# A change to a kernel

A Trainium2 kernel in Tile. Each change is traced through the code before it is run; then its result is given, and at the end why.

## The inputs

From the reference program:

~~~python
D_MODEL = 2048
BATCH = 1
SEQ = 512
DEPTH = 1
MLA_HEADS = 8
MLA_Q_RANK = 512
MLA_KV_RANK = 256
MLA_NOPE_DIM = 128
MLA_ROPE_DIM = 64
MLA_QK_DIM = MLA_NOPE_DIM + MLA_ROPE_DIM
MLA_V_DIM = 128
MLA_WIDTH = MLA_HEADS * MLA_V_DIM
ROPE_THETA = 10000.0
Q_BLOCK = 128
NEG_INF = -1e30
GLA_HEADS = 4
GLA_VALUE_DIM = D_MODEL // 2
GLA_KEY_DIM = GLA_VALUE_DIM // 2
GLA_HEAD_K = GLA_KEY_DIM // GLA_HEADS
GLA_HEAD_V = GLA_VALUE_DIM // GLA_HEADS
GLA_GATE_RANK = 16
GLA_GATE_TAU = 16.0
GLA_CHUNK = 64
MIX_WIDTH = MLA_WIDTH + GLA_VALUE_DIM
IN_SPLITS = (MLA_Q_RANK, MLA_KV_RANK, MLA_ROPE_DIM,
             GLA_KEY_DIM, GLA_KEY_DIM, GLA_VALUE_DIM, GLA_GATE_RANK, GLA_VALUE_DIM)
IN_COLS = sum(IN_SPLITS)
D_FF = -(-8 * D_MODEL // (3 * 256)) * 256
N_MOD = 6
RMS_EPS = 1e-6
kernel_name = "hybrid_mla_gla_sandwich_adaln_block"
_drawn_inputs = setup_inputs
def setup_inputs(seed: int = 0) -> dict:
    key = jax.random.key(seed)
    ks = jax.random.split(key, 24)
    f32 = jnp.float32
    L = DEPTH
    def nrm(k, shape, scale):
        return jax.random.normal(k, shape, f32) * scale
    def gain(k, shape):
        return 1.0 + 0.02 * jax.random.normal(k, shape, f32)
    offsets = jax.random.randint(ks[2], (BATCH, 1), 0, 4096, dtype=jnp.int32)
    positions = offsets + jnp.arange(SEQ, dtype=jnp.int32)[None, :]
    return {
        'x': nrm(ks[0], (BATCH, SEQ, D_MODEL), 1.0),
        'c': nrm(ks[1], (BATCH, D_MODEL), 1.0),
        'positions': positions,
        'w_ada': nrm(ks[3], (L, D_MODEL, N_MOD * D_MODEL), D_MODEL ** -0.5),
        'b_ada': nrm(ks[4], (L, N_MOD * D_MODEL), 0.01),
        'g_pre_mix': gain(ks[5], (L, D_MODEL)),
        'g_post_mix': gain(ks[6], (L, D_MODEL)),
        'w_in': nrm(ks[7], (L, D_MODEL, IN_COLS), D_MODEL ** -0.5),
        'g_q': gain(ks[8], (L, MLA_Q_RANK)),
        'w_uq': nrm(ks[9], (L, MLA_Q_RANK, MLA_HEADS * MLA_QK_DIM), MLA_Q_RANK ** -0.5),
        'g_kv': gain(ks[10], (L, MLA_KV_RANK)),
        'w_uk': nrm(ks[11], (L, MLA_KV_RANK, MLA_HEADS * MLA_NOPE_DIM), MLA_KV_RANK ** -0.5),
        'w_uv': nrm(ks[12], (L, MLA_KV_RANK, MLA_HEADS * MLA_V_DIM), MLA_KV_RANK ** -0.5),
        'w_gate_up': nrm(ks[13], (L, GLA_GATE_RANK, GLA_KEY_DIM), GLA_GATE_RANK ** -0.5),
        'b_gate': nrm(ks[14], (L, GLA_KEY_DIM), 0.1),
        'g_gla': gain(ks[15], (L, GLA_HEAD_V)),
        'w_out': nrm(ks[16], (L, MIX_WIDTH, D_MODEL), MIX_WIDTH ** -0.5),
        'g_pre_ffn': gain(ks[17], (L, D_MODEL)),
        'g_post_ffn': gain(ks[18], (L, D_MODEL)),
        'w_ffn_gate': nrm(ks[19], (L, D_MODEL, D_FF), D_MODEL ** -0.5),
        'w_ffn_up': nrm(ks[20], (L, D_MODEL, D_FF), D_MODEL ** -0.5),
        'w_ffn_down': nrm(ks[21], (L, D_FF, D_MODEL), D_FF ** -0.5),
    }
def setup_inputs(seed=0):
    import zlib
    import numpy as np
    out = dict(_drawn_inputs(seed))
    spreads = {}
    factors = {'g_pre_mix': 3.062,
     'g_post_mix': 5.035,
     'g_q': 8.0,
     'g_kv': 8.0,
     'g_gla': 16.941,
     'g_pre_ffn': 13.057,
     'g_post_ffn': 21.781}
    for name, (base, spread) in spreads.items():
        noise = np.random.default_rng([zlib.crc32(name.encode()), seed]).standard_normal(out[name].shape)
        drawn = base * np.exp(spread * noise) if base else spread * noise
        out[name] = __import__('jax').numpy.asarray(drawn.astype(out[name].dtype))
    for name, factor in factors.items():
        out[name] = (out[name] * factor).astype(out[name].dtype)
    return out
~~~

## The kernel

This version passes the check below.

~~~python
import itertools
import math
from contextlib import ExitStack, contextmanager
import numpy as np
import concourse.bass as bass
import concourse.tile as tile
from concourse import mybir
from concourse._compat import with_exitstack
F32 = mybir.dt.float32
F32R = mybir.dt.float32r
I32 = mybir.dt.int32
AF = mybir.ActivationFunctionType
ALU = mybir.AluOpType
AX = mybir.AxisListType
PSUM = bass.MemoryType.PSUM
DRAM = bass.MemoryType.DRAM
P = 128
S = 512
D = 2048
KT = D // P
DFF = 5632
NFC = DFF // 512
NT = S // P
EPS = 1e-6
MAGIC = 12582912.0
N_T2 = 62
BUFS = {"pr": 3, "pT": 2}
ATT_SCALE = 192.0 ** -0.5
GLA_SCALE = 128.0 ** -0.5
INV2PI = []
_rest = 1.0 / (2.0 * math.pi)
for _ in range(4):
    _e = math.floor(math.log2(abs(_rest)))
    _q = 2.0 ** (_e - 11)
    _c = round(_rest / _q) * _q
    INV2PI.append(_c)
    _rest -= _c
C_BADA, C_GPRE, C_GPOST, C_GPREF, C_GPOSTF, C_GQ, C_GKV, C_GGLA = 0, 96, 112, 128, 144, 160, 164, 166
N_COLS = 168
K_ID, K_MASK, K_U, K_PQ, K_PD, K_DD, K_FREQ = 0, 128, 256, 384, 512, 640, 768
N_CST = 769
def shape_constants():
    cst = np.zeros((P, N_CST), np.float32)
    i = np.arange(P)
    row, col = i[:, None], i[None, :]
    cst[:, K_ID:K_ID + P] = row == col
    cst[:, K_MASK:K_MASK + P] = np.where(col <= row, 0.0, -1e30)
    cst[:, K_U:K_U + P] = np.where((row <= col) & (row // 64 == col // 64), 1.0 / 16.0, 0.0)
    cst[:, K_PQ:K_PQ + P] = row == (col ^ 32)
    cst[:, K_PD:K_PD + P] = (row - 64) == ((col % 64) ^ 32)
    cst[:, K_DD:K_DD + P] = (row - 64) == (col % 64)
    freq = np.array([1.0, 0.7498942017555237, 0.5623413324356079, 0.4216965138912201, 0.3162277638912201, 0.23713736236095428, 0.17782793939113617, 0.1333521455526352, 0.10000000149011612, 0.07498941570520401, 0.05623412877321243, 0.04216964915394783, 0.03162277862429619, 0.0237137358635664, 0.017782794311642647, 0.01333521492779255, 0.009999999776482582, 0.007498942315578461, 0.005623413249850273, 0.0042169648222625256, 0.003162277862429619, 0.0023713738191872835, 0.0017782794311642647, 0.0013335214462131262, 0.0010000000474974513, 0.0007498941849917173, 0.000562341301701963, 0.00042169648804701865, 0.0003162277862429619, 0.0002373713848291114, 0.00017782794020604342, 0.0001333521504420787], np.float32)
    cst[:, K_FREQ] = freq[i % 32]
    sel = np.zeros((P, 2, 4, P), np.float32)
    for b in range(4):
        hit = row == 32 * b + col % 32
        sel[:, 0, b] = hit
        sel[:, 1, b] = np.where(hit, np.where(col % 64 < 32, -1.0, 1.0), 0.0)
    return cst, sel.reshape(P, 1024)
@with_exitstack
def block_kernel(ctx, tc, xT, x, c, pos, w_ada, cols, w_g1, w_kqvr, w_uq, w_uk, w_uv, wg17,
                 w_out, w_fg, w_fu, w_fd, cst, sel, out):
    nc = tc.nc
    ep = ctx.enter_context
    cp = ep(tc.tile_pool(name="cp", bufs=1))
    sp = ep(tc.tile_pool(name="sp", bufs=N_T2))
    wp = ep(tc.tile_pool(name="wp", bufs=4))
    sm = ep(tc.tile_pool(name="sm", bufs=8))
    pp = ep(tc.tile_pool(name="pp", bufs=4, space=PSUM))
    dp = ep(tc.tile_pool(name="dp", bufs=1, space=DRAM))
    V, A, T = nc.vector, nc.scalar, nc.tensor
    dma = nc.sync.dma_start
    dma2 = nc.gpsimd.dma_start
    uid = [0]
    last_dve = [None]
    def nm(s):
        uid[0] += 1
        return f"{s}_{uid[0]}"
    @contextmanager
    def in_order():
        n0 = len(nc.cur_bb.bb.instructions)
        yield
        prev = None
        for i in nc.cur_bb.bb.instructions[n0:]:
            if i.engine == mybir.EngineType.PE:
                if prev is not None:
                    tc.add_manual_dep(i, prev.name, mybir.DependencyInfo(
                        mybir.DependencyClass.NoSync, mybir.DependencyReason.DATA), reason="in order")
                prev = i
    def t2(dt=F32, n=512):
        return sp.tile([P, n], dt, tag="t2k", name=nm("t"))
    def bank(g):
        return pp.tile([P, 512], F32, tag="ps" + g, name=nm("ps"), bufs=4)
    def small(n, tag, bufs=8):
        return sm.tile([P, n], F32, tag=tag, name=nm(tag), bufs=bufs)
    crow = [t2() for _ in range(4)]
    for n in range(4):
        dma(out=crow[n][0:1, :], in_=c[:, n * 512:(n + 1) * 512])
    cs = cp.tile([P, N_CST], F32, name="cs")
    dma(out=cs[:, :P], in_=cst[:, :P])
    pc = cp.tile([P, N_COLS], F32, name="pc")
    dma(out=pc, in_=cols)
    xn = []
    for k in range(KT):
        t = t2()
        dma(out=t, in_=xT[k])
        xn.append(t)
    cB = wp.tile([P, D], F32, tag="wr", name="cB")
    ones = cp.tile([P, P], F32, name="ones")
    V.memset(ones, 1.0)
    bias = cp.tile([P, 4], F32, name="bias")
    V.memset(bias[:, 0:1], math.pi / 2)
    V.memset(bias[:, 1:2], 1.0)
    halfpi_b, one_b = bias[:, 0:1], bias[:, 1:2]
    ident = cs[:, K_ID:K_ID + P]
    dmask = cs[:, K_MASK:K_MASK + P]
    U = cs[:, K_U:K_U + P]
    for n in range(4):
        A.activation(crow[n][0:1, :], crow[n][0:1, :], AF.Silu)
    for n in range(4):
        ps = bank("A")
        T.matmul(ps, lhsT=ones[0:1, :], rhs=crow[n][0:1, :], start=True, stop=True)
        V.tensor_copy(out=cB[:, n * 512:(n + 1) * 512], in_=ps)
    def rsqrt(src, n, w=1):
        v, y, b = small(w, "rv"), small(w, "ry"), small(w, "rb")
        V.tensor_scalar(v, src, 1.0 / n, EPS, op0=ALU.mult, op1=ALU.add)
        A.activation(y, v, AF.Sqrt)
        V.reciprocal(y, y)
        V.scalar_tensor_tensor(out=b, in0=v, scalar=-0.5, in1=y, op0=ALU.mult, op1=ALU.mult)
        V.tensor_tensor(out=b, in0=b, in1=y, op=ALU.mult)
        V.scalar_tensor_tensor(out=y, in0=b, scalar=1.5, in1=y, op0=ALU.add, op1=ALU.mult)
        return y
    def token_sums(sqs, n):
        ps = bank("B")
        for t in range(NT):
            for i, sq in enumerate(sqs):
                T.matmul(ps[:, t:t + 1], lhsT=sq[:, t * P:(t + 1) * P], rhs=ones[:, 0:1],
                         start=(i == 0), stop=(i == len(sqs) - 1))
        r = rsqrt(ps[:, 0:NT], n, NT)
        return diagonals([r[:, t:t + 1] for t in range(NT)])
    def diagonals(columns):
        dg = t2()
        for k, col in enumerate(columns):
            last_dve[0] = V.tensor_scalar(dg[:, k * P:(k + 1) * P], ident, col, None, op0=ALU.mult)
        return dg
    def spread(dg, row=None):
        ps = bank("B")
        row = t2() if row is None else row
        T.matmul(ps, lhsT=ones, rhs=dg, start=True, stop=True)
        A.copy(out=row, in_=ps)
        return row
    def token_rows(sqs, n):
        return spread(token_sums(sqs, n))
    def load_split(src, nkt, ncol):
        raw = wp.tile([P, 2048], F32, tag="wr", name=nm("wr"))
        dma(out=raw[:, :nkt * ncol], in_=src)
        per = 1024 // ncol if ncol <= 1024 else 1
        parts = []
        for k0 in range(0, nkt, per):
            n = min(per, nkt - k0) * ncol
            r = raw[:, k0 * ncol:k0 * ncol + n]
            hi = wp.tile([P, 1024], F32R, tag="wh", name=nm("hi"), bufs=8)
            lo = wp.tile([P, 1024], F32R, tag="wh", name=nm("lo"), bufs=8)
            A.copy(out=hi[:, :n], in_=r)
            V.tensor_tensor(out=lo[:, :n], in0=r, in1=hi[:, :n], op=ALU.subtract)
            for k in range(min(per, nkt - k0)):
                parts.append((hi[:, k * ncol:(k + 1) * ncol], lo[:, k * ncol:(k + 1) * ncol]))
        return parts
    def split(src, hi, lo):
        V.tensor_copy(out=hi, in_=src)
        V.tensor_tensor(out=lo, in0=src, in1=hi, op=ALU.subtract)
    def mm3(ps, lh, rh, start, stop):
        (a, b), (c_, d_) = lh, rh
        T.matmul(ps, lhsT=a, rhs=c_, start=start, stop=False)
        T.matmul(ps, lhsT=a, rhs=d_, start=False, stop=False)
        T.matmul(ps, lhsT=b, rhs=c_, start=False, stop=stop)
    def cut(pair, a, n):
        return pair[0][:, a:a + n], pair[1][:, a:a + n]
    adac = cp.tile([P, 96], F32, name="adac")
    def ada(j):
        raw = wp.tile([P, 2048], F32, tag="wr", name=nm("wr"))
        dma(out=raw, in_=w_ada[j])
        V.tensor_tensor_reduce(out=raw, in0=raw, in1=cB, scale=1.0, scalar=0.0,
                               op0=ALU.mult, op1=ALU.add, accum_out=adac[:, j:j + 1])
    b1 = cp.tile([P, 32], F32, name="b1")
    V.tensor_scalar(b1[:, 0:16], pc[:, 16:32], 1.0, None, op0=ALU.add)
    V.tensor_scalar(b1[:, 16:32], pc[:, 64:80], 1.0, None, op0=ALU.add)
    scol = cp.tile([P, 32], F32, name="scol")
    shcol = cp.tile([P, 32], F32, name="shcol")
    ggcol = cp.tile([P, 32], F32, name="ggcol")
    def mod_cols(i, j0, n):
        o, s = 48 * i, slice(16 * i + j0, 16 * i + j0 + n)
        g = pc[:, (C_GPRE, C_GPREF)[i] + j0:(C_GPRE, C_GPREF)[i] + j0 + n]
        V.tensor_tensor(out=scol[:, s], in0=adac[:, o + 16 + j0:o + 16 + j0 + n], in1=b1[:, s], op=ALU.add)
        V.tensor_tensor(out=scol[:, s], in0=scol[:, s], in1=g, op=ALU.mult)
        V.tensor_tensor(out=shcol[:, s], in0=adac[:, o + j0:o + j0 + n], in1=pc[:, o + j0:o + j0 + n], op=ALU.add)
    def gate_rows(i, rows):
        o = 48 * i + 32
        s = slice(16 * i, 16 * i + 16)
        gp = (C_GPOST, C_GPOSTF)[i]
        V.tensor_tensor(out=ggcol[:, s], in0=adac[:, o:o + 16], in1=pc[:, o:o + 16], op=ALU.add)
        V.tensor_tensor(out=ggcol[:, s], in0=ggcol[:, s], in1=pc[:, gp:gp + 16], op=ALU.mult)
        return [spread(diagonals([ggcol[:, 16 * i + 4 * n + k:16 * i + 4 * n + k + 1] for k in range(4)]), rows[n])
                for n in range(4)]
    part = [None] * 4
    for k in range(KT):
        sq = t2()
        A.activation(sq, xn[k], AF.Square)
        if k < 4:
            part[k] = sq
        else:
            V.tensor_tensor(out=part[k % 4], in0=part[k % 4], in1=sq, op=ALU.add)
    V.tensor_tensor(out=part[0], in0=part[0], in1=part[1], op=ALU.add)
    V.tensor_tensor(out=part[2], in0=part[2], in1=part[3], op=ALU.add)
    V.tensor_tensor(out=part[0], in0=part[0], in1=part[2], op=ALU.add)
    rs = token_rows([part[0]], D)
    behind = last_dve[0]
    for k in range(KT):
        nc.gpsimd.tensor_tensor(out=xn[k], in0=xn[k], in1=rs, op=ALU.mult)
    hT = []
    def modulate(k):
        ada(16 + k)
        ada(k)
        mod_cols(0, k, 1)
        h, hi, lo = t2(), t2(F32R), t2(F32R)
        A.activation(hi, xn[k], AF.Identity, scale=scol[:, k:k + 1], bias=shcol[:, k:k + 1])
        A.activation(h, xn[k], AF.Identity, scale=scol[:, k:k + 1], bias=shcol[:, k:k + 1])
        V.tensor_tensor(out=lo, in0=h, in1=hi, op=ALU.subtract)
        hT.append((hi, lo))
    def evict(pss):
        res = []
        for i, ps in enumerate(pss):
            t = t2()
            (A.copy if i % 2 else V.tensor_copy)(out=t, in_=ps)
            res.append(t)
        return res
    def spill(tiles, name):
        res = []
        for t in tiles:
            d = dp.tile([P, 512], F32, name=nm(name))
            dma2(out=d, in_=t)
            res.append(d)
        return res
    def fetch(d):
        t = t2()
        dma2(out=t, in_=d)
        return t
    def g1_sweep(k0, k1, ahead):
        pss = [bank("A") for _ in range(4)] + [bank("B") for _ in range(3)]
        for k in range(k0, k1):
            if k % 2 == 0:
                w = load_split(w_g1[k // 2], 2, 896)
            if len(hT) < min(KT, k + 1 + ahead):
                modulate(len(hT))
            for b in range(7):
                mm3(pss[b], cut(w[k % 2], b * P, P), hT[k], k == k0, k == k1 - 1)
        return pss
    def two_sweep(c0, q0, q1, token_major, ahead):
        pss = [bank("A") for _ in range(4)] + [bank("B") for _ in range(4)]
        for kq in range(q0, q1):
            for half in range(2):
                w = load_split(w_kqvr[c0 + half, kq], 4, 512)
                for k in range(ahead[2 * (kq - q0) + half]):
                    modulate(len(hT))
                for k in range(4):
                    for b in range(4):
                        first, last = kq == q0 and k == 0, kq == q1 - 1 and k == 3
                        if token_major:
                            mm3(pss[4 * half + b], cut(hT[4 * kq + k], b * P, P), w[k], first, last)
                        else:
                            mm3(pss[4 * half + b], cut(w[k], b * P, P), hT[4 * kq + k], first, last)
        return pss
    def add_up(pss, parts):
        for ps, t in zip(pss, parts):
            V.tensor_tensor(out=t, in0=ps, in1=t, op=ALU.add)
    with tc.issue_after(behind.ins):
        modulate(0)
        g1 = evict(g1_sweep(0, 4, 0))
    qk = evict(two_sweep(0, 0, 2, False, (2, 1, 1, 0)))
    vp = evict(two_sweep(2, 0, 2, True, (1, 1, 1, 2)))
    add_up(g1_sweep(4, KT, 8), g1)
    dma2(out=cs[:, P:], in_=cst[:, P:])
    cq, akr = g1[:6], g1[6]
    def split_new(t):
        hi, lo = t2(F32R), t2(F32R)
        split(t, hi, lo)
        return hi, lo
    def lowrank(tiles, n, g0):
        sqs = [t2() for _ in tiles]
        for t, sq in zip(tiles, sqs):
            A.activation(sq, t, AF.Square)
        r = token_rows(sqs, n)
        for i, t in enumerate(tiles):
            V.scalar_tensor_tensor(out=t, in0=t, scalar=pc[:, g0 + i:g0 + i + 1], in1=r, op0=ALU.mult, op1=ALU.mult)
    lowrank(cq[4:], 256, C_GKV)
    lowrank(cq[:4], 512, C_GQ)
    selt = wp.tile([P, 2048], F32, tag="wr", name="selt")
    dma2(out=selt[:, :1024], in_=sel)
    pi = t2(I32, P)
    for b in range(4):
        dma2(out=pi[32 * b:32 * b + 32, :], in_=pos[b:b + 1].partition_broadcast(32))
    rt = [t2(F32, P) for _ in range(5)]
    ang, al, tt, fr, acc = rt
    ah = t2(F32R, P)
    V.tensor_copy(out=ang, in_=pi)
    V.tensor_scalar(ang, ang, cs[:, K_FREQ:K_FREQ + 1], None, op0=ALU.mult)
    V.tensor_copy(out=ah, in_=ang)
    V.tensor_tensor(out=al, in0=ang, in1=ah, op=ALU.subtract)
    V.tensor_tensor(out=ang, in0=ang, in1=al, op=ALU.subtract)
    def frac(dst, t):
        V.tensor_scalar(fr, t, MAGIC, None, op0=ALU.add)
        V.scalar_tensor_tensor(out=dst, in0=fr, scalar=-MAGIC, in1=t, op0=ALU.add, op1=ALU.subtract)
    first = True
    for part in (ang, al):
        for ci, cc in enumerate(INV2PI):
            V.tensor_scalar(tt, part, cc, None, op0=ALU.mult)
            frac(tt, tt)
            if ci == 0:
                frac(tt, tt)
                V.tensor_scalar(tt, tt, -1.0, None, op0=ALU.mult)
            if first:
                V.tensor_copy(out=acc, in_=tt)
            else:
                V.tensor_tensor(out=acc, in0=acc, in1=tt, op=ALU.add)
            first = False
    frac(acc, acc)
    V.scalar_tensor_tensor(out=tt, in0=acc, scalar=-1.0, in1=acc, op0=ALU.mult, op1=ALU.max)
    A.activation(al, acc, AF.Sin, scale=6.283185)
    A.activation(ang, tt, AF.Sin, scale=-6.283185, bias=halfpi_b)
    for half in range(2):
        pss = [bank("A") for _ in range(4)]
        for kq in (2, 3):
            w = load_split(w_kqvr[half, kq], 4, 512)
            for k in range(4):
                for b in range(4):
                    mm3(pss[b], cut(w[k], b * P, P), hT[4 * kq + k], kq + k == 2, kq + k == 6)
        add_up(pss, qk[4 * half:4 * half + 4])
    qk = spill(qk, "qk")
    def ada_rest():
        for o in (64, 48, 32):
            for i in range(16):
                ada(o + i)
                if o + i == 63:
                    mod_cols(1, 0, 16)
                yield
        while True:
            yield
    more = ada_rest()
    vd, rd = [], []
    def fill_vr():
        for ci in range(4):
            pss = [bank("A") for _ in range(4)]
            k0 = 2 if ci < 2 else 0
            for kq in range(k0, 4):
                w = load_split(w_kqvr[2 + ci, kq], 4, 512)
                for _ in range(3):
                    next(more)
                for k in range(4):
                    for b in range(4):
                        first, last = kq == k0 and k == 0, kq + k == 6
                        if ci < 2:
                            mm3(pss[b], cut(hT[4 * kq + k], b * P, P), w[k], first, last)
                        else:
                            mm3(pss[b], cut(w[k], b * P, P), hT[4 * kq + k], first, last)
                if kq == 3:
                    if ci < 2:
                        add_up(pss, vp[4 * ci:4 * ci + 4])
                        vd.append(spill(vp[4 * ci:4 * ci + 4], "v"))
                    else:
                        for ps in pss:
                            t = t2()
                            A.activation(t, ps, AF.Silu)
                            rd.extend(spill([t], "r"))
                yield
    mixd = [None] * 16
    og = [[None] * 4 for _ in range(NT)]
    mixm = [None] * 8
    def fill_out():
        todo = [(n, q) for n in range(4) for q in range(2)]
        ahead = load_split(w_out[0, 0], 4, 512)
        for i, (n, q) in enumerate(todo):
            w = ahead
            if i < 7:
                ahead = load_split(w_out[todo[i + 1]], 4, 512)
            for _ in range(1 + q):
                next(more)
            if q == 0:
                pss = [bank("A") for _ in range(NT)]
            for t in range(NT):
                for k in range(4):
                    mm3(pss[t], cut(mixm[4 * q + k], t * P, P), w[k], q + k == 0, q + k == 4)
                if q == 1:
                    o = t2()
                    (A.copy if t % 2 else V.tensor_copy)(out=o, in_=pss[t])
                    og[t][n] = spill([o], "og")[0]
                yield
    fills = fill_vr()
    fill = lambda: next(fills, None)
    tabs = []
    for which, src in ((0, ang), (1, al)):
        ps = bank("B")
        for b in range(4):
            T.matmul(ps[:, b * P:(b + 1) * P], lhsT=selt[:, which * 512 + b * P:which * 512 + (b + 1) * P],
                     rhs=src, start=True, stop=True)
        t = t2()
        A.copy(out=t, in_=ps)
        tabs.append(t)
    cosT, sinT = tabs
    def rope(dst, raw_ps, swp_ps):
        V.tensor_tensor(out=dst, in0=raw_ps, in1=cosT, op=ALU.mult)
        s = t2()
        V.tensor_tensor(out=s, in0=swp_ps, in1=sinT, op=ALU.mult)
        V.tensor_tensor(out=dst, in0=dst, in1=s, op=ALU.add)
    krope = t2()
    ps1, ps2 = bank("B"), bank("B")
    T.matmul(ps1, lhsT=cs[:, K_DD:K_DD + P], rhs=akr, start=True, stop=True)
    T.matmul(ps2, lhsT=cs[:, K_PD:K_PD + P], rhs=akr, start=True, stop=True)
    rope(krope, ps1, ps2)
    a17 = t2()
    V.memset(a17[0:32, :], 1.0)
    V.tensor_copy(out=a17[0:16, :], in_=akr[0:16, :])
    ckv = [split_new(t) for t in cq[4:]]
    cqn = [split_new(t) for t in cq[:4]]
    def v_half(half):
        w = load_split(w_uv[half], 2, 512)
        pss = [bank("B") for _ in range(4)]
        for k in range(2):
            for b in range(4):
                mm3(pss[b], cut(ckv[k], b * P, P), w[k], k == 0, k == 1)
        return evict(pss)
    def mla_proj(p):
        w = load_split(w_uq[p], 4, 384)
        pss = [bank("B") for _ in range(3)]
        for k in range(4):
            for b in range(3):
                mm3(pss[b], cut(w[k], b * P, P), cqn[k], k == 0, k == 3)
        qraw = t2()
        A.copy(out=qraw, in_=pss[2])
        qn = evict(pss[:2])
        sw = bank("B")
        T.matmul(sw, lhsT=cs[:, K_PQ:K_PQ + P], rhs=qraw, start=True, stop=True)
        qr = t2()
        rope(qr, qraw, sw)
        w = load_split(w_uk[p], 2, 256)
        pss = [bank("B") for _ in range(2)]
        for k in range(2):
            for b in range(2):
                mm3(pss[b], cut(w[k], b * P, P), ckv[k], k == 0, k == 1)
        return qn, qr, evict(pss)
    def scores(pj, h, i):
        qn, qr, kn = pj
        hh = h % 2
        rows = slice(64 * hh, 64 * hh + 64)
        W = (i + 1) * P
        qs = slice(i * P, (i + 1) * P)
        sc = bank("B")
        T.matmul(sc[:, :W], lhsT=qn[hh][:, qs], rhs=kn[hh][:, :W], start=True, stop=False)
        T.matmul(sc[:, :W], lhsT=qr[rows, qs], rhs=krope[rows, :W], start=False, stop=True)
        V.tensor_tensor(out=sc[:, qs], in0=sc[:, qs], in1=dmask, op=ALU.add)
        mx = small(1, "mx")
        V.tensor_reduce(out=mx, in_=sc[:, :W], axis=AX.X, op=ALU.max)
        V.tensor_scalar(mx, mx, -ATT_SCALE, None, op0=ALU.mult)
        pr = sm.tile([P, 512], F32, tag="pr", name=nm("pr"), bufs=BUFS["pr"])
        sumc = small(1, "sum")
        A.activation(pr[:, :W], sc[:, :W], AF.Exp, scale=ATT_SCALE, bias=mx, accum_out=sumc)
        rc = small(1, "rc")
        V.reciprocal(rc, sumc)
        V.tensor_scalar(pr[:, :W], pr[:, :W], rc, None, op0=ALU.mult)
        return pr
    heads = {}
    def values(pr, vh, h, i):
        W = (i + 1) * P
        qs = slice(i * P, (i + 1) * P)
        pt = bank("B")
        for j in range(i + 1):
            T.transpose(pt[:, j * P:(j + 1) * P], pr[:, j * P:(j + 1) * P], ident)
        pT = sm.tile([P, 512], F32, tag="pT", name=nm("pT"), bufs=BUFS["pT"])
        A.copy(out=pT[:, :W], in_=pt[:, :W])
        if i == 0:
            heads[h] = bank("B")
        po = heads[h]
        for j in range(i + 1):
            T.matmul(po[:, qs], lhsT=vh[j][:, (h % 4) * P:(h % 4 + 1) * P], rhs=pT[:, j * P:(j + 1) * P],
                     start=(j == 0), stop=(j == i))
        if i == NT - 1:
            o = t2()
            A.copy(out=o, in_=po)
            if h < 6:
                mixd[h] = spill([o], "mix")[0]
            else:
                mixm[h] = split_new(o)
    la, attz, gm = [], [], []
    def gla_gates():
        wg = t2()
        dma2(out=wg[:17, :], in_=wg17)
        gpre, gexp = [], []
        for t in range(NT):
            ps = bank("B")
            T.matmul(ps, lhsT=a17[0:17, t * P:(t + 1) * P], rhs=wg[:17, :], start=True, stop=True)
            g = t2()
            A.copy(out=g, in_=ps)
            gpre.append(g)
            e = t2()
            V.scalar_tensor_tensor(out=e, in0=g, scalar=-1.0, in1=g, op0=ALU.mult, op1=ALU.min)
            gexp.append(e)
        for e in gexp:
            A.activation(e, e, AF.Exp)
        for e in gexp:
            A.activation(e, e, AF.Ln, bias=one_b)
        for g, e in zip(gpre, gexp):
            V.scalar_tensor_tensor(out=g, in0=g, scalar=0.0, in1=e, op0=ALU.min, op1=ALU.subtract)
            la.append(g)
        gm.append(t2(I32))
        for t in range(NT):
            V.tensor_scalar(gm[0][:, t * P:(t + 1) * P], U, 16.0, None, op0=ALU.mult)
        for i in range(2):
            z = t2()
            V.memset(z, 0.0)
            attz.append(z)
    pend = []
    LOOK = 2
    def attend(pj, vh, h, i):
        pend.append((scores(pj, h, i), vh, h, i))
        if len(pend) > LOOK:
            values(*pend.pop(0))
    vg = []
    def gla_head(g):
        q_, k_ = fetch(qk[g]), fetch(qk[4 + g])
        if g % 2 == 0:
            vg[:] = [fetch(d) for d in vd[g // 2]]
        vt = list(vg)
        vo = (g % 2) * 256
        yield
        bc = bank("B")
        for t in range(NT):
            T.matmul(bc[:, t * P:(t + 1) * P], lhsT=la[t][:, g * P:(g + 1) * P], rhs=U, start=True, stop=True)
        e1, e2, e3 = t2(), t2(), t2()
        last = small(8, "last")
        bcv = bc.rearrange("p (n c) -> p n c", c=64)
        V.tensor_copy(out=last, in_=bcv[:, :, 63])
        A.activation(e1, bc, AF.Exp)
        A.activation(e2, bc, AF.Exp, scale=-1.0)
        V.tensor_tensor(out=e3.rearrange("p (n c) -> p n c", c=64), in0=bcv,
                        in1=last.unsqueeze(2).to_broadcast([P, 8, 64]), op=ALU.subtract)
        A.activation(e3, e3, AF.Exp, scale=-1.0)
        dec = small(8, "dec")
        A.activation(dec, last, AF.Exp)
        V.scalar_tensor_tensor(out=e1, in0=q_, scalar=GLA_SCALE, in1=e1, op0=ALU.mult, op1=ALU.mult)
        V.tensor_tensor(out=e2, in0=k_, in1=e2, op=ALU.mult)
        V.tensor_tensor(out=e3, in0=k_, in1=e3, op=ALU.mult)
        yield
        at = bank("B")
        for t in range(NT):
            s = slice(t * P, (t + 1) * P)
            T.matmul(at[:, s], lhsT=e2[:, s], rhs=e1[:, s], start=True, stop=True)
        az = attz[g % 2]
        V.copy_predicated(out=az, mask=gm[0], data=at)
        kd = bank("B")
        for t in range(NT):
            s = slice(t * P, (t + 1) * P)
            T.transpose(kd[:, s], e3[:, s], ident)
        kdT = t2()
        A.copy(out=kdT, in_=kd)
        yield
        st = [t2() for _ in range(4)]
        state = lambda n: st[(n - 1) // 2][:, ((n - 1) % 2) * 256:((n - 1) % 2) * 256 + 256]
        for tp in range(2):
            ds = [bank("B"), bank("B")]
            for t in (2 * tp, 2 * tp + 1):
                for par in range(2):
                    n = 2 * t + par
                    if n == 7:
                        continue
                    T.matmul(ds[par][:, (t % 2) * 256:(t % 2) * 256 + 256],
                             lhsT=kdT[64 * par:64 * par + 64, t * P:(t + 1) * P],
                             rhs=vt[t][64 * par:64 * par + 64, vo:vo + 256], start=True, stop=True)
            for n in range(4 * tp, min(4 * tp + 4, 7)):
                d = ds[n % 2][:, ((n // 2) % 2) * 256:((n // 2) % 2) * 256 + 256]
                if n == 0:
                    V.tensor_copy(out=state(1), in_=d)
                else:
                    V.scalar_tensor_tensor(out=state(n + 1), in0=state(n), scalar=dec[:, n:n + 1], in1=d,
                                           op0=ALU.mult, op1=ALU.add)
            yield
        rg = [fetch(rd[2 * g + b]) for b in range(2)]
        po = [bank("B"), bank("B")]
        sqs = [t2(), t2()]
        for b in range(2):
            vs = slice(vo + b * P, vo + (b + 1) * P)
            for t in range(NT):
                T.matmul(po[b][:, t * P:(t + 1) * P], lhsT=vt[t][:, vs], rhs=az[:, t * P:(t + 1) * P],
                         start=(t == 0), stop=False)
            for n in range(1, 8):
                T.matmul(po[b][:, n * 64:(n + 1) * 64], lhsT=state(n)[:, b * P:(b + 1) * P],
                         rhs=e1[:, n * 64:(n + 1) * 64], start=False, stop=(n == 7))
            A.activation(sqs[b], po[b], AF.Square)
            yield
        dg = token_sums(sqs, 256)
        yield
        r = spread(dg)
        for b in range(2):
            o = t2()
            V.scalar_tensor_tensor(out=o, in0=po[b], scalar=pc[:, C_GGLA + b:C_GGLA + b + 1], in1=r,
                                   op0=ALU.mult, op1=ALU.mult)
            V.tensor_tensor(out=o, in0=o, in1=rg[b], op=ALU.mult)
            mixg[2 * g + b] = o
    mixg = [None] * 8
    gens = [gla_head(g) for g in range(4)]
    for p in range(4):
        if p % 2 == 0:
            vh = v_half(p // 2)
        pj = mla_proj(p)
        for u in range(8):
            attend(pj, vh, 2 * p + u // 4, u % 4)
            if u % 3 == 1:
                fill()
            if p == 3 and u in (0, 3):
                for h in range(u, u + 3):
                    mixm[h] = split_new(fetch(mixd[h]))
            if p == 3 and u == 2:
                gla_gates()
            if p == 3 and u == 5:
                next(gens[0])
                next(gens[0])
    while pend:
        values(*pend.pop(0))
    for _ in fills:
        pass
    chunks = fill_out()
    with in_order():
        for slot in range(19):
            for g in range(4):
                if 0 <= slot - 4 * g < 7:
                    next(gens[g], None)
                    next(chunks)
                if slot == 4 * g - 2:
                    next(gens[g])
                    next(gens[g])
        for _ in chunks:
            pass
    ggm = gate_rows(0, [sm.tile([P, 512], F32, tag=t, name=nm("gg"), bufs=BUFS[t]) for t in ("pr", "pr", "pT", "pT")])
    x1d = [dp.tile([P, D], F32, name=f"x1d{t}") for t in range(NT)]
    mixg = [split_new(o) for o in mixg]
    osum = cp.tile([P, 16], F32, name="osum")
    hT = [(t2(F32R), t2(F32R)) for _ in range(KT)]
    def second_norm(t):
        v = small(1, "v1")
        V.tensor_reduce(out=v, in_=osum[:, 4 * t:4 * t + 4], axis=AX.X, op=ALU.add)
        v = rsqrt(v, D)
        xs = small(4, "xs")
        xt = wp.tile([P, 2048], F32, tag="wr", name=nm("wr"))
        dma(out=xt, in_=x[t])
        for n in range(4):
            xs_ = xt[:, n * 512:(n + 1) * 512]
            V.scalar_tensor_tensor(out=og[t][n], in0=og[t][n], scalar=v, in1=xs_, op0=ALU.mult, op1=ALU.add)
            dma2(out=x1d[t][:, n * 512:(n + 1) * 512], in_=og[t][n])
            A.activation(xs_, og[t][n], AF.Square, accum_out=xs[:, n:n + 1])
        v2 = small(1, "v2")
        V.tensor_reduce(out=v2, in_=xs, axis=AX.X, op=ALU.add)
        v2 = rsqrt(v2, D)
        dg = t2(F32, P)
        V.tensor_scalar(dg, ident, v2, None, op0=ALU.mult)
        for n in range(4):
            ps = bank("B")
            for k in range(4):
                T.matmul(ps[:, k * P:(k + 1) * P], lhsT=og[t][n][:, k * P:(k + 1) * P], rhs=dg, start=True, stop=True)
            h2 = t2()
            for k in range(4):
                kk = 4 * n + k
                A.activation(h2[:, k * P:(k + 1) * P], ps[:, k * P:(k + 1) * P], AF.Identity,
                             scale=scol[:, 16 + kk:17 + kk], bias=shcol[:, 16 + kk:17 + kk])
            for k in range(4):
                hi, lo = hT[4 * n + k]
                h, s = h2[:, k * P:(k + 1) * P], slice(t * P, (t + 1) * P)
                V.tensor_copy(out=hi[:, s], in_=h)
                V.tensor_tensor(out=lo[:, s], in0=h, in1=hi[:, s], op=ALU.subtract)
    for th in range(2):
        toks = (2 * th, 2 * th + 1)
        for n in range(4):
            pss = {t: bank("A") for t in toks}
            for q in range(2):
                w = load_split(w_out[n, 2 + q], 4, 512)
                for k in range(4):
                    for t in toks:
                        mm3(pss[t], cut(mixg[4 * q + k], t * P, P), w[k], q + k == 0, q + k == 4)
            for t in toks:
                o = og[t][n] = fetch(og[t][n])
                V.tensor_tensor(out=o, in0=pss[t], in1=o, op=ALU.add)
                sq = t2()
                A.activation(sq, o, AF.Square, accum_out=osum[:, 4 * t + n:4 * t + n + 1])
                nc.gpsimd.tensor_tensor(out=o, in0=o, in1=ggm[n], op=ALU.mult)
        for t in toks:
            second_norm(t)
    facc = [[None] * 4 for _ in range(NT)]
    def up_group(wsrc, c_, pss, s):
        for kq in range(4):
            w = load_split(wsrc[c_, kq], 4, 512)
            for k in range(4):
                hh = tuple(v[:, s] for v in hT[4 * kq + k])
                for b in range(4):
                    mm3(pss[b][:, s], cut(w[k], b * P, P), hh, kq + k == 0, kq + k == 6)
    def down_group(c_, gu):
        for n in range(4):
            w = load_split(w_fd[c_, n], 4, 512)
            for t in range(NT):
                ps = bank("AB"[t % 2])
                for k in range(4):
                    mm3(ps, cut(gu[k], t * P, P), w[k], k == 0, k == 3)
                if c_ == 0:
                    facc[t][n] = t2()
                    V.tensor_copy(out=facc[t][n], in_=ps)
                else:
                    V.tensor_tensor(out=facc[t][n], in0=ps, in1=facc[t][n], op=ALU.add)
    def silu_all(pg):
        res = []
        for ps in pg:
            s = t2()
            A.activation(s, ps, AF.Silu)
            res.append(s)
        return res
    def gated(sg, pu):
        res = []
        for s, ps in zip(sg, pu):
            V.tensor_tensor(out=s, in0=ps, in1=s, op=ALU.mult)
            hi, lo = t2(F32R), t2(F32R)
            A.copy(out=hi, in_=s)
            V.tensor_tensor(out=lo, in0=s, in1=hi, op=ALU.subtract)
            res.append((hi, lo))
        return res
    every = slice(0, 512)
    pg, pu = [bank("A") for _ in range(4)], [bank("B") for _ in range(4)]
    for s in (slice(0, 256), slice(256, 512)):
        up_group(w_fg, 0, pg, s)
        up_group(w_fu, 0, pu, s)
    gu = gated(silu_all(pg), pu)
    for c_ in range(1, NFC):
        pg = [bank("A") for _ in range(4)]
        up_group(w_fg, c_, pg, every)
        sg = silu_all(pg)
        if c_ in (2, 3, 4, 5):
            for i in range(4):
                ada(80 + 4 * (c_ - 2) + i)
        if c_ < NFC - 1:
            down_group(c_ - 1, gu)
        pu = [bank("B") for _ in range(4)]
        up_group(w_fu, c_, pu, every)
        if c_ == NFC - 1:
            ggf = gate_rows(1, [None] * 4)
            down_group(c_ - 1, gu)
        gu = gated(sg, pu)
    wl = []
    for n in range(4):
        raw = wp.tile([P, 2048], F32, tag="wr", name=nm("wr"))
        dma(out=raw, in_=w_fd[NFC - 1, n])
        row = []
        for k in range(4):
            hi, lo = t2(F32R), t2(F32R)
            r = raw[:, k * 512:(k + 1) * 512]
            A.copy(out=hi, in_=r)
            nc.gpsimd.tensor_tensor(out=lo, in0=r, in1=hi, op=ALU.subtract)
            row.append((hi, lo))
        wl.append(row)
    fsum = cp.tile([P, 16], F32, name="fsum")
    for t in range(NT):
        xt = wp.tile([P, 2048], F32, tag="wr", name=nm("wr"))
        dma(out=xt, in_=x1d[t])
        for n in range(4):
            ps = bank("AB"[t % 2])
            for k in range(4):
                mm3(ps, cut(gu[k], t * P, P), wl[n][k], k == 0, k == 3)
            f = facc[t][n]
            V.tensor_tensor(out=f, in0=ps, in1=f, op=ALU.add)
            sq = t2()
            A.activation(sq, f, AF.Square, accum_out=fsum[:, 4 * t + n:4 * t + n + 1])
            nc.gpsimd.tensor_tensor(out=f, in0=f, in1=ggf[n], op=ALU.mult)
        v = small(1, "v1")
        V.tensor_reduce(out=v, in_=fsum[:, 4 * t:4 * t + 4], axis=AX.X, op=ALU.add)
        v = rsqrt(v, D)
        for n in range(4):
            f = facc[t][n]
            V.scalar_tensor_tensor(out=f, in0=f, scalar=v, in1=xt[:, n * 512:(n + 1) * 512],
                                   op0=ALU.mult, op1=ALU.add)
            dma(out=out[t, :, n * 512:(n + 1) * 512], in_=f)
def pieces(w, kq, nc):
    k, n = w.shape
    return w.reshape(k // (P * kq), kq, P, n // nc, nc).transpose(3, 0, 2, 1, 4).reshape(
        n // nc, k // (P * kq), P, kq * nc)
def lay_out(i):
    a = {}
    x = np.asarray(i["x"])[0]
    a["xT"] = x.T.reshape(KT, P, S)
    a["x"] = x.reshape(NT, P, D)
    a["c"] = np.asarray(i["c"])
    a["pos"] = np.asarray(i["positions"]).reshape(4, P)
    a["w_ada"] = np.asarray(i["w_ada"])[0].T.reshape(96, P, D)
    colsrc = [i[n] for n in ("b_ada", "g_pre_mix", "g_post_mix", "g_pre_ffn", "g_post_ffn", "g_q", "g_kv", "g_gla")]
    a["cols"] = np.concatenate([np.asarray(v)[0].reshape(-1, P).T for v in colsrc], axis=1)
    w = np.asarray(i["w_in"])[0]
    g1 = np.concatenate([w[:, :768], w[:, 2880:2896], np.zeros((D, 48), w.dtype), w[:, 768:832]], axis=1)
    a["w_g1"] = pieces(g1, 2, 896)[0]
    kqvr = np.concatenate([w[:, 832:2880], w[:, 2896:3920]], axis=1)
    a["w_kqvr"] = pieces(kqvr, 4, 512)
    uq = np.asarray(i["w_uq"])[0].reshape(512, 4, 2, 192)
    uq = np.concatenate([uq[..., :128].reshape(512, 4, 256), uq[..., 128:].reshape(512, 4, 128)], axis=2)
    a["w_uq"] = pieces(uq.reshape(512, 1536), 4, 384)[:, 0]
    a["w_uk"] = pieces(np.asarray(i["w_uk"])[0], 2, 256)[:, 0]
    a["w_uv"] = pieces(np.asarray(i["w_uv"])[0], 2, 512)[:, 0]
    a["wg17"] = np.concatenate([np.asarray(i["w_gate_up"])[0], np.asarray(i["b_gate"])], axis=0)
    a["w_out"] = pieces(np.asarray(i["w_out"])[0], 4, 512)
    a["w_fg"] = pieces(np.asarray(i["w_ffn_gate"])[0], 4, 512)
    a["w_fu"] = pieces(np.asarray(i["w_ffn_up"])[0], 4, 512)
    a["w_fd"] = pieces(np.asarray(i["w_ffn_down"])[0], 4, 512).transpose(1, 0, 2, 3)
    a["cst"], a["sel"] = shape_constants()
    return {k: np.ascontiguousarray(v) for k, v in a.items()}
def kernel(**inputs):
    import concourse.bacc as bacc
    from concourse.bass_utils import run_bass_kernel_spmd
    nc = bacc.Bacc("TRN2", target_bir_lowering=False, num_devices=1)
    arrays = lay_out(inputs)
    args = [nc.dram_tensor(n, v.shape, mybir.dt.from_np(v.dtype), kind="ExternalInput").ap()
            for n, v in arrays.items()]
    args.append(nc.dram_tensor("y", (NT, P, D), F32, kind="ExternalOutput").ap())
    with tile.TileContext(nc) as tc:
        block_kernel(tc, *args)
    r = run_bass_kernel_spmd(nc, [arrays], core_ids=[0])
    return r.results[0]["y"].reshape(1, S, D)
~~~

## The check

Each version is built for the chip and then run in the instruction-level simulator with its race detector on. The run must end, and the outputs must be finite and agree with the reference within bounds. A version can fail by a data race, a semaphore race, a deadlock, NaN or inf, wrong values, a read of memory that it has not written, or a refusal by the build. The simulator fills memory that was never written with NaN and refuses most reads of bytes that still belong to an earlier tile. Tile gives a tile its slot at its first write; tiles of one tag take their slots in the order in which the code first writes them, while other ready work may be reordered; a deadlock over slots is found when the kernel is built.

## Change 1, to the kernel above

~~~diff
--- before.py
+++ after.py
@@ -58,7 +58,7 @@
         sel[:, 1, b] = np.where(hit, np.where(col % 64 < 32, -1.0, 1.0), 0.0)
     return cst, sel.reshape(P, 1024)
 @with_exitstack
-def block_kernel(ctx, tc, xT, x, c, pos, w_ada, cols, w_g1, w_kqvr, w_uq, w_uk, w_uv, wg17,
+def block_kernel(ctx, tc, x, c, pos, w_ada, cols, w_g1, w_kqvr, w_uq, w_uk, w_uv, wg17,
                  w_out, w_fg, w_fu, w_fd, cst, sel, out):
     nc = tc.nc
     ep = ctx.enter_context
@@ -72,7 +72,7 @@
     dma = nc.sync.dma_start
     dma2 = nc.gpsimd.dma_start
     uid = [0]
-    last_dve = [None]
+    last_act = [None]
     def nm(s):
         uid[0] += 1
         return f"{s}_{uid[0]}"
@@ -100,11 +100,10 @@
     dma(out=cs[:, :P], in_=cst[:, :P])
     pc = cp.tile([P, N_COLS], F32, name="pc")
     dma(out=pc, in_=cols)
-    xn = []
-    for k in range(KT):
-        t = t2()
-        dma(out=t, in_=xT[k])
-        xn.append(t)
+    xt_ = [[t2() for _ in range(4)] for _ in range(NT)]
+    for t in range(NT):
+        for n in range(4):
+            dma(out=xt_[t][n], in_=x[t, :, n * 512:(n + 1) * 512])
     cB = wp.tile([P, D], F32, tag="wr", name="cB")
     ones = cp.tile([P, P], F32, name="ones")
     V.memset(ones, 1.0)
@@ -117,6 +116,7 @@
     U = cs[:, K_U:K_U + P]
     for n in range(4):
         A.activation(crow[n][0:1, :], crow[n][0:1, :], AF.Silu)
+    A.activation(bias[:, 2:3], one_b, AF.Sqrt)
     for n in range(4):
         ps = bank("A")
         T.matmul(ps, lhsT=ones[0:1, :], rhs=crow[n][0:1, :], start=True, stop=True)
@@ -124,7 +124,7 @@
     def rsqrt(src, n, w=1):
         v, y, b = small(w, "rv"), small(w, "ry"), small(w, "rb")
         V.tensor_scalar(v, src, 1.0 / n, EPS, op0=ALU.mult, op1=ALU.add)
-        A.activation(y, v, AF.Sqrt)
+        last_act[0] = A.activation(y, v, AF.Sqrt)
         V.reciprocal(y, y)
         V.scalar_tensor_tensor(out=b, in0=v, scalar=-0.5, in1=y, op0=ALU.mult, op1=ALU.mult)
         V.tensor_tensor(out=b, in0=b, in1=y, op=ALU.mult)
@@ -141,7 +141,7 @@
     def diagonals(columns):
         dg = t2()
         for k, col in enumerate(columns):
-            last_dve[0] = V.tensor_scalar(dg[:, k * P:(k + 1) * P], ident, col, None, op0=ALU.mult)
+            V.tensor_scalar(dg[:, k * P:(k + 1) * P], ident, col, None, op0=ALU.mult)
         return dg
     def spread(dg, row=None):
         ps = bank("B")
@@ -202,21 +202,25 @@
         V.tensor_tensor(out=ggcol[:, s], in0=ggcol[:, s], in1=pc[:, gp:gp + 16], op=ALU.mult)
         return [spread(diagonals([ggcol[:, 16 * i + 4 * n + k:16 * i + 4 * n + k + 1] for k in range(4)]), rows[n])
                 for n in range(4)]
-    part = [None] * 4
+    dgx = []
+    for t in range(NT):
+        xs, sq = small(4, "xs"), t2()
+        for n in range(4):
+            A.activation(sq, xt_[t][n], AF.Square, accum_out=xs[:, n:n + 1])
+        v = small(1, "v1")
+        V.tensor_reduce(out=v, in_=xs, axis=AX.X, op=ALU.add)
+        v = rsqrt(v, D)
+        dg = t2(F32, P)
+        behind = V.tensor_scalar(dg, ident, v, None, op0=ALU.mult)
+        dgx.append(dg)
+    xn = []
     for k in range(KT):
-        sq = t2()
-        A.activation(sq, xn[k], AF.Square)
-        if k < 4:
-            part[k] = sq
-        else:
-            V.tensor_tensor(out=part[k % 4], in0=part[k % 4], in1=sq, op=ALU.add)
-    V.tensor_tensor(out=part[0], in0=part[0], in1=part[1], op=ALU.add)
-    V.tensor_tensor(out=part[2], in0=part[2], in1=part[3], op=ALU.add)
-    V.tensor_tensor(out=part[0], in0=part[0], in1=part[2], op=ALU.add)
-    rs = token_rows([part[0]], D)
-    behind = last_dve[0]
-    for k in range(KT):
-        nc.gpsimd.tensor_tensor(out=xn[k], in0=xn[k], in1=rs, op=ALU.mult)
+        ps, t_ = bank("AB"[k % 2]), t2()
+        for t in range(NT):
+            T.matmul(ps[:, t * P:(t + 1) * P], lhsT=xt_[t][k // 4][:, (k % 4) * P:(k % 4 + 1) * P], rhs=dgx[t],
+                     start=True, stop=True)
+        A.copy(out=t_, in_=ps)
+        xn.append(t_)
     hT = []
     def modulate(k):
         ada(16 + k)
@@ -273,7 +277,7 @@
     def add_up(pss, parts):
         for ps, t in zip(pss, parts):
             V.tensor_tensor(out=t, in0=ps, in1=t, op=ALU.add)
-    with tc.issue_after(behind.ins):
+    with tc.issue_after(behind.ins), tc.issue_after(last_act[0].ins):
         modulate(0)
         g1 = evict(g1_sweep(0, 4, 0))
     qk = evict(two_sweep(0, 0, 2, False, (2, 1, 1, 0)))
@@ -660,6 +664,7 @@
         v2 = rsqrt(v2, D)
         dg = t2(F32, P)
         V.tensor_scalar(dg, ident, v2, None, op0=ALU.mult)
+        yield
         for n in range(4):
             ps = bank("B")
             for k in range(4):
@@ -674,31 +679,41 @@
                 h, s = h2[:, k * P:(k + 1) * P], slice(t * P, (t + 1) * P)
                 V.tensor_copy(out=hi[:, s], in_=h)
                 V.tensor_tensor(out=lo[:, s], in0=h, in1=hi[:, s], op=ALU.subtract)
+            yield
+    norms = iter(())
+    def advance(n):
+        for _ in range(n):
+            next(norms, None)
+    def out_group(n, toks, steps=0):
+        pss = {t: bank("A") for t in toks}
+        for q in range(2):
+            w = load_split(w_out[n, 2 + q], 4, 512)
+            for k in range(4):
+                for t in toks:
+                    mm3(pss[t], cut(mixg[4 * q + k], t * P, P), w[k], q + k == 0, q + k == 4)
+            advance(steps)
+        for t in toks:
+            o = og[t][n] = fetch(og[t][n])
+            V.tensor_tensor(out=o, in0=pss[t], in1=o, op=ALU.add)
+            A.activation(pss[t], o, AF.Square, accum_out=osum[:, 4 * t + n:4 * t + n + 1])
+            nc.gpsimd.tensor_tensor(out=o, in0=o, in1=ggm[n], op=ALU.mult)
+    for n in range(1):
+        out_group(n, range(NT))
     for th in range(2):
         toks = (2 * th, 2 * th + 1)
-        for n in range(4):
-            pss = {t: bank("A") for t in toks}
-            for q in range(2):
-                w = load_split(w_out[n, 2 + q], 4, 512)
-                for k in range(4):
-                    for t in toks:
-                        mm3(pss[t], cut(mixg[4 * q + k], t * P, P), w[k], q + k == 0, q + k == 4)
-            for t in toks:
-                o = og[t][n] = fetch(og[t][n])
-                V.tensor_tensor(out=o, in0=pss[t], in1=o, op=ALU.add)
-                sq = t2()
-                A.activation(sq, o, AF.Square, accum_out=osum[:, 4 * t + n:4 * t + n + 1])
-                nc.gpsimd.tensor_tensor(out=o, in0=o, in1=ggm[n], op=ALU.mult)
-        for t in toks:
-            second_norm(t)
+        for n in range(1, 4):
+            out_group(n, toks, 2)
+        advance(10)
+        norms = itertools.chain(*[second_norm(t) for t in toks])
     facc = [[None] * 4 for _ in range(NT)]
-    def up_group(wsrc, c_, pss, s):
+    def up_group(wsrc, c_, pss, s, steps=0):
         for kq in range(4):
             w = load_split(wsrc[c_, kq], 4, 512)
             for k in range(4):
                 hh = tuple(v[:, s] for v in hT[4 * kq + k])
                 for b in range(4):
                     mm3(pss[b][:, s], cut(w[k], b * P, P), hh, kq + k == 0, kq + k == 6)
+            advance(steps)
     def down_group(c_, gu):
         for n in range(4):
             w = load_split(w_fd[c_, n], 4, 512)
@@ -729,9 +744,10 @@
         return res
     every = slice(0, 512)
     pg, pu = [bank("A") for _ in range(4)], [bank("B") for _ in range(4)]
-    for s in (slice(0, 256), slice(256, 512)):
-        up_group(w_fg, 0, pg, s)
-        up_group(w_fu, 0, pu, s)
+    up_group(w_fg, 0, pg, slice(0, 256), 3)
+    advance(10)
+    up_group(w_fu, 0, pu, every)
+    up_group(w_fg, 0, pg, slice(256, 512))
     gu = gated(silu_all(pg), pu)
     for c_ in range(1, NFC):
         pg = [bank("A") for _ in range(4)]
@@ -788,7 +804,6 @@
 def lay_out(i):
     a = {}
     x = np.asarray(i["x"])[0]
-    a["xT"] = x.T.reshape(KT, P, S)
     a["x"] = x.reshape(NT, P, D)
     a["c"] = np.asarray(i["c"])
     a["pos"] = np.asarray(i["positions"]).reshape(4, P)
~~~

### Trace

1. Hunks in order.
- Signature and `lay_out`: `xT` goes; the remaining dict order is x, c, pos, w_ada, cols and so on.
- `last_dve` becomes `last_act`, set in `rsqrt`.
- Loads: 16 `t2k` tiles `xt_[t][n]`, token-major, replace the 16 feature-major tiles.
- A dummy Sqrt writes `bias[:, 2:3]`.
- First norm: `xs`, `v1`, `rv/ry/rb` smalls, four `dgx` diagonals, then 16 groups of four matmuls in banks A/B and 16 new `xn` tiles.
- `issue_after` is doubled.
- `second_norm` becomes a generator with five yields; `advance`, `out_group` and `norms` are new.
- Output projection: n=0 for all four tokens, then n=1..3 by token pair; the Square's discarded output goes to `pss[t]`.
- `up_group` gets `steps`; the first FFN chunk is reordered.

2. Arguments. The order of `a` with `xT` gone is x, c, pos, w_ada, cols, w_g1 ... cst, sel, and the signature starts `x, c, pos, w_ada, cols, w_g1`. They match, and `y` is appended last as `out`. No remaining line names `xT`.

3. Dummy Sqrt. `bias` is [P,4]; column 1 is memset to 1.0 before `A.activation(bias[:, 2:3], one_b, AF.Sqrt)`. The output is column 2, which nobody reads; columns 0 and 1 are untouched.

4. First norm, values. For t=0, four Squares overwrite one `sq`, each with its own `accum_out=xs[:, n:n + 1]`; n=0..3 fills all four columns before `V.tensor_reduce`. `rsqrt(v, D)` gives 1/rms per token, and `dgx[0]` is `ident` times it. `ident` lies in `cs[:, :P]`, loaded before. Then for k=0, t=0: lhsT = `xt_[0][0][:, 0:128]` (token, feature), rhs = diagonal (token, token); the product is x[token, feature]·r[token] at [feature, token]. For k=7: tile `xt_[t][1]`, columns 384..511, features 896..1023, as chunk 7 requires. For k=15: `xt_[t][3]`, columns 384..511. The four matmuls fill all 512 columns of `ps` before `A.copy(out=t_, in_=ps)`. Four groups with `start=True` in one bank: each clears the whole bank's bits, but each is a single completed matmul, so no partial sum is lost. The Trainium skill's PSUM page says only the bits are cleared, not the data.

5. Slots early. Live: 16 `xt_`, 4 `dgx`, up to 16 `xn`, one `sq`, some `crow`: about 41 of 62. After the last k, `xt_` and `dgx` are dead. The later picture loses the old `rs` and gains nothing. Smalls: `xs` and `v1` have 8 buffers, four used here. PSUM tags A and B rotate, each bank released by its `A.copy`, before `g1_sweep` takes seven.

6. `issue_after`. `behind` is now the last `tensor_scalar` for `dgx[3]`, and `last_act[0]` the Sqrt for t=3. Could that form a cycle? Block instructions on VectorE and ScalarE follow these two, and neither depends on anything inside the block; the 16 `A.copy` lines that make `xn` are traced before the `with`, so they carry no such edge. Edges only point backward in code order.

7. Generator coverage. `second_norm` yields once after `dg` and once for each n: five. `chain` over two needs ten `next` calls to run all code (the sixth finishes the first and enters the second). In th=0 `norms` is empty, so 3·2·2=12 steps do nothing and `advance(10)` does nothing. Then `norms` holds tokens 0 and 1. In th=1, 12 steps ≥ 10 run both completely. Then tokens 2 and 3 are chained; `up_group(w_fg, 0, pg, slice(0, 256), 3)` makes 4·3=12 steps, draining them. `advance` reads `norms` from the enclosing scope at call time, so the reassignment is seen. `itertools` is imported.

8. Are the generator's inputs written when it starts? For t=0, `og[0][0]` and `osum` column 0 come from `out_group(0, range(NT))`; columns 1..3 from th=0. For t=3, column 12 comes from n=0 and 13..15 from th=1. Complete. The FFN slice 0:256 reads tokens 0 and 1, already written to `hT`; `up_group(w_fu, 0, pu, every)` comes after both other tokens are written. Slice 256:512 for `pg` follows as well.

9. Slots at the output stage, by code order. `mixg` holds 16 tiles until the last `out_group`; `hT` grows to 32. n=0 fetches four `og`, th=0 adds six: 26 in all. In th=1, n=1: the first four steps run token 0 to n=2, so 24 of `hT` are written; `og` then is 1+4+2, plus two fetches. At n=2, q=0: the fifth step ends token 0 (32 `hT`), the sixth makes `dg` for token 1: 32+16+8 (`og`: 4 of token 1, 4 of tokens 2/3)+`dg` = 57, and `h2` makes 58. At n=2's fetches token 1 has two left and tokens 2/3 reach six: 32+16+8+1=57. At n=3: 56. All stay below 62, so no first write waits for a later release. Removing the `sq` tile helps here.

10. PSUM in that stage. n=0 uses four A banks, later groups two; norms use only B. Could `pu`, created before the norms of tokens 2 and 3, hold the B banks? A tile gets its slot at its first write, and `pu` is first written after `norms` is drained. `pg` holds all four A banks throughout, and no norm asks for A.

11. `A.activation(pss[t], o, AF.Square, accum_out=...)`: ScalarE writes fp32 to PSUM, a 4-byte dtype, which the PSUM page allows. VectorE's read of the same bank is earlier and is Tile-tracked, since same-bank pairs from two engines are serialised. The next owner starts with `start=True`.

12. `pg` halves share a bank: the group on 0:256 is closed at kq=3, k=3 before the one on 256:512 starts, so its clear harms nothing. `pu` is now one group over 512 columns, `kq + k == 0` only at the first and 6 only at the last.

13. `wp` tags: `xt` in `second_norm` is last used before the first yield, so it is not held across loads; with `cB` and one raw weight tile it needs three of four `wr`. `w` uses four of eight `wh`.

14. Weighing. No step leads to a failure. The riskiest new access is the `og`/`hT`/`mixg` overlap at th=1, which peaks near 58 of `N_T2 = 62`; next is the doubled `issue_after`, whose edges all point backward. The line that closes the first is `advance(steps)` draining tokens 0 and 1 as tokens 2 and 3 are fetched. The forecast is a pass.

Verdict before the run: it passes the check (chance of passing: 88 in 100).

### Result

The version passed the check.

## Why change 1 passed

A near version deadlocked:

~~~text
DeadlockException: Deadlock detected!
Tile ps_1392_6537 (needed by I-6538, InstMatmult from kernel.py::667) is waiting for a slot of tag 'psB' of pool 'pp' (bufs=4); all of that tag's slots are held by ps_1329_6057, ps_1330_6058, ps_1331_6059, ps_1332_6060.
Tile hi_1432_6981 (needed by I-6983, InstTensorCopy from kernel.py::164) is waiting for a slot of tag 'wh' of pool 'wp' (bufs=8); all of that tag's slots are held by hi_1422_6865, hi_1424_6869, hi_1427_6923, hi_1429_6927, lo_1423_6866, lo_1425_6870, lo_1428_6924, lo_1430_6928.
[cut]
~~~

From that version to this one (the hunks that bear on the fault; 10 others are left out):

~~~diff
--- before.py
+++ after.py
@@ -741,7 +745,8 @@
     every = slice(0, 512)
     pg, pu = [bank("A") for _ in range(4)], [bank("B") for _ in range(4)]
-    for s in (slice(0, 256), slice(256, 512)):
-        up_group(w_fg, 0, pg, s, 2)
-        up_group(w_fu, 0, pu, s, 2)
+    up_group(w_fg, 0, pg, slice(0, 256), 3)
+    advance(10)
+    up_group(w_fu, 0, pu, every)
+    up_group(w_fg, 0, pg, slice(256, 512))
     gu = gated(silu_all(pg), pu)
     for c_ in range(1, NFC):
~~~

The place most likely to break is psB, four banks, shared by `second_norm` and `pu`. In this version `up_group(w_fg, 0, pg, slice(0, 256), 3)` advances 4·3 = 12 steps. Two chained norms need 10, so every `bank("B")` of tokens 2 and 3 is requested before `up_group(w_fu, 0, pu, every)` first writes `pu`. `advance(10)` is only a backstop.

The near version used `up_group(w_fg, 0, pg, s, 2)`: 8 of 10 steps, ending after token 3's n=1. Then `up_group(w_fu, 0, pu, s, 2)` wrote all four B banks in its first kq, and only then advanced to token 3's n=2, which needs a B bank. `pu` is released by `gated`, after slice 256:512, which reads the `hT` that n=2 must still write. That is a cycle.

The message fits: `ps_1392_6537`, for an InstMatmult, waits on psB held by `ps_1329_6057` to `ps_1332_6060`, the four consecutive tiles of `pu`; counted on from `ps_1332` by the `nm` calls of the printed code, `ps_1392` is the bank of token 3's n=2. The `wh` wait is likely its consequence: blocked weight tiles. In the starting kernel `second_norm` ran whole before `pu`.

The rule is slot allocation at first write, in code order within a tag, stated with the check; the message confirms it.

The trace in hindsight. The forecast was right. Step 10 decided it: `pu` is first written after `norms` is drained, and step 7's counts (ten calls needed, 12 given) support it; both recount correctly. Step 9's peak of 58 also recounts: 32+16+8+1, plus `h2`. Step 14 ranked that t2k overlap riskiest, but the near run broke in psB, closed in step 10. The pass settles, for the build and simulator, the doubts about t2k slots, psB and the doubled `issue_after`; the chip was not run. No step rested on left-out lines.

To carry over. When a generator's steps are interleaved into a matmul loop, count that all steps needing a PSUM tag run before a long-lived group takes every bank of that tag, above all if that group also needs the generator's output.
